# A change to a kernel

A Trainium2 kernel in Tile. Each change is traced through the code before it is run; then its result is given, and at the end why.

## The inputs

From the reference program:

~~~python
D_MODEL = 1024
BATCH = 1
SEQ = 512
DEPTH = 1
DILATED_GROUPS = ((128, 1), (512, 4), (2048, 16))
N_ATT_GROUPS = 3
ATT_HEADS_PER_GROUP = 4
ATT_HEAD_DIM = 128
ATT_WIDTH = N_ATT_GROUPS * ATT_HEADS_PER_GROUP * ATT_HEAD_DIM
ATT_OUT_WIDTH = ATT_HEADS_PER_GROUP * ATT_HEAD_DIM
ATT_Q_BLOCK = 128
ROPE_THETA = 500000.0
ROPE_DIMS = ATT_HEAD_DIM // 4
MLSTM_HEADS = 4
MLSTM_WIDTH = D_MODEL
MLSTM_HEAD_DIM = MLSTM_WIDTH // MLSTM_HEADS
MLSTM_CHUNK = 64
CONV_WIDTH = 4
D_FF = ((8 * D_MODEL // 3 + 127) // 128) * 128
RMS_EPS = 1e-6
COL_SIZES = (ATT_WIDTH, ATT_WIDTH, ATT_WIDTH, 2 * MLSTM_WIDTH, MLSTM_WIDTH, MLSTM_WIDTH,
             MLSTM_HEADS, MLSTM_HEADS, D_MODEL, D_MODEL)
IN_WIDTH = 3 * ATT_WIDTH + 4 * MLSTM_WIDTH + 2 * MLSTM_HEADS + 2 * D_MODEL
DEPTH_2 = 2
N_MIXERS = 2
N_HEADS = 16
HEAD_DIM = 64
N_KV_HEADS = 4
GROUP = N_HEADS // N_KV_HEADS
IDX_HEADS = 8
IDX_DIM = 64
TOPK_MAX = 256
Q_BLOCK = 128
ROPE_THETA_2 = 10000.0
CONV_WIDTH_2 = 3
def setup_inputs(seed=0):
    out = dict(first_inputs(seed))
    for name, value in second_inputs(seed + 1).items():
        if name != "x":
            out[name + "_2"] = value
    return out
def setup_inputs(seed=0):
    import zlib
    import numpy as np
    out = dict(_drawn_inputs(seed))
    spreads = {}
    factors = {'conv_b': 8.0,
     'mlstm_i_bias': 64.0,
     'ffn2_post_g': 3.201,
     'norm1_g_2': 6.359,
     'norm2_g_2': 8.0,
     'attn_q_norm_g_2': 8.0,
     'attn_k_norm_g_2': 8.0,
     'idx_k_ln_g_2': 8.0,
     'idx_k_ln_b_2': 8.0}
    for name, (base, spread) in spreads.items():
        noise = np.random.default_rng([zlib.crc32(name.encode()), seed]).standard_normal(out[name].shape)
        drawn = base * np.exp(spread * noise) if base else spread * noise
        out[name] = __import__('jax').numpy.asarray(drawn.astype(out[name].dtype))
    for name, factor in factors.items():
        out[name] = (out[name] * factor).astype(out[name].dtype)
    return out
~~~

## The kernel

This version passes the check below. Parts that the changes do not touch are left out, as marked.

~~~python
import math
from contextlib import ExitStack
import numpy as np
import concourse.bass as bass
import concourse.tile as tile
from concourse import mybir
from concourse._compat import with_exitstack
F32 = mybir.dt.float32
F32R = mybir.dt.float32r
BF = mybir.dt.bfloat16
I32 = mybir.dt.int32
AF = mybir.ActivationFunctionType
ALU = mybir.AluOpType
AX = mybir.AxisListType
P = 128
S = 512
D = 1024
ND = D // P
NT = S // P
DFF = 2816
EPS = 1e-6
NEG = -1e30
STAGES = ("ffn1", "mix", "ffn2", "dsa", "ffn3", "conv", "ffn4")
MIX_COLS = {}
# ... lines 25 to 29 left out
DSA_COLS = {"q": 0, "k": 1024, "v": 1280, "qi": 1536, "ki": 2048, "wi": 2112}
C_ID, C_INV, C_PERM, C_ZSEL, C_EXP, C_MASK, C_ROPC, C_ROPS, C_END = (
    0, 128, 130, 258, 458, 714, 1866, 2378, 2890)
C_KEEP = C_PERM
# ... lines 34 to 60 left out
class Weights:
    NRAW, NHL = 3, 4
    def __init__(self, nc, raw_pool, hl_pool, plan):
        self.nc, self.rp, self.hp = nc, raw_pool, hl_pool
        self.units = []
        self.chunks = []
        for key, src, kt, cols, subs in plan:
            self.chunks.append((src, kt, cols, len(self.units) + len(subs)))
            for s in subs:
                self.units.append((key, len(self.chunks) - 1, s))
        self.raw = {}
        self.parts = {}
        self.n_load = self.n_split = self.n_take = self.n_done = 0
        self.pool_lo = False
    def _load(self):
        src, kt, cols, _ = self.chunks[self.n_load]
        t = self.rp.tile([P, kt, cols], F32, tag="raw", name=f"raw{self.n_load}")
        self.nc.sync.dma_start(t, src)
        self.raw[self.n_load] = t
        self.n_load += 1
    def _loads(self):
        whole = 0
        if self.n_split < len(self.units):
            whole = self.units[self.n_split][1]
        else:
            whole = len(self.chunks)
        while self.n_load < min(len(self.chunks), whole + self.NRAW):
            self._load()
    def pump(self, most=None):
# ... lines 90 to 93 left out
        while self.n_split < limit:
# ... lines 95 to 98 left out
            hi = self.hp.tile(shape, F32R, tag="whi", name=f"whi{self.n_split}")
            lo = self.hp.tile(shape, F32R, tag="wlo", name=f"wlo{self.n_split}")
# ... lines 101 to 106 left out
    def take(self, key):
        if self.n_split <= self.n_take:
            self.pump()
        assert self.units[self.n_take][0] == key, (self.units[self.n_take][0], key)
        got = self.parts.pop(self.n_take)
        self.n_take += 1
        return got
    def done(self, n=1):
        self.n_done += n
        self.pump()
def chunk_T(key, w, k0, kt, c0, cols):
    src = w[k0 * P:(k0 + kt) * P, c0:c0 + cols].rearrange("(k p) c -> p k c", p=P)
    subs = [(0, kt, c, min(c + P, cols)) for c in range(0, cols, P)]
    return (key, src, kt, cols, subs)
def chunk_N(key, w, k0, kt, c0, cols):
    src = w[k0 * P:(k0 + kt) * P, c0:c0 + cols].rearrange("(k p) c -> p k c", p=P)
    subs = [(k, k + 2, 0, cols) for k in range(0, kt, 2)]
    return (key, src, kt, cols, subs)
HALVES = ((0, 12), (12, 10))
def plan_ffn(n, wg, wu, wd):
    plan = []
    for t0, nt in HALVES:
        for c in range(t0, t0 + nt, 2):
            plan.append(chunk_T(n, wg, 0, ND, c * P, 256))
            plan.append(chunk_T(n, wu, 0, ND, c * P, 256))
        for c in range(0, D, 256):
            plan.append(chunk_T(n, wd, t0, nt // 2, c, 256))
            plan.append(chunk_T(n, wd, t0 + nt // 2, nt // 2, c, 256))
    return plan
def plan_mix(A):
    w = A["w_in"][0]
    C = MIX_COLS
    plan = []
    for g in range(3):
        plan += [chunk_N("mix", w, k, 4, C["v"] + 512 * g, 512) for k in (0, 4)]
    for hh in range(4):
        for n in ("q", "k"):
            plan += [chunk_T("mix", w, 0, ND, C[n] + 512 * g + P * hh, P) for g in range(3)]
    def qk(n):
        return [chunk_T("mix", w, 0, ND, C["qk"] + o + 256 * n, 256) for o in (0, 1024)]
    plan += [chunk_T("mix", w, 0, ND, C["ga"] + 256 * n, 256) for n in range(4)]
    plan += qk(0)
    for g in range(2):
        plan += [chunk_N("mix", w, k, 4, C["vm"] + 512 * g, 512) for k in (0, 4)]
    for n in range(1, 4):
        plan += qk(n)
    plan += [chunk_T("mix", A["w_att_branch"][0], 0, 4, P * d, 256) for d in range(0, ND, 2)]
    for n in range(4):
        plan.append(chunk_T("mix", w, 0, ND, C["om"] + 256 * n, 256))
    for d in range(0, ND, 2):
        plan.append(chunk_T("mix", w, 0, ND, C["gm"] + P * d, 256))
        plan.append(chunk_T("mix", A["w_mlstm_branch"][0], 0, ND, P * d, 256))
    for d in range(0, ND, 2):
        plan.append(chunk_T("mix", A["w_out"][0], 0, ND, P * d, 256))
    return plan
def plan_dsa(A):
    w = A["attn_w_in_2"][0]
    C = DSA_COLS
    plan = [chunk_T("dsa", w, 0, ND, C["qi"] + 256 * c, 256) for c in range(2)]
    plan.append(chunk_T("dsa", w, 0, ND, C["ki"], 72))
    plan += [chunk_T("dsa", w, 0, ND, C["k"], 256), chunk_T("dsa", w, 0, ND, C["v"], 256)]
    plan += [chunk_T("dsa", w, 0, ND, C["q"] + 256 * c, 256) for c in range(4)]
    plan += [chunk_T("dsa", A["attn_w_out_2"][0], 0, ND, 256 * c, 256) for c in range(4)]
    return plan
def plan_conv(A):
    w = A["conv_w_in_2"][0]
    plan = []
    for d in range(0, ND, 2):
        for n in (1, 2, 0):
            plan.append(chunk_T("conv", w, 0, ND, D * n + P * d, 256))
    plan += [chunk_T("conv", A["conv_w_out_2"][0], 0, ND, 256 * c, 256) for c in range(4)]
    return plan
@with_exitstack
def body(ctx: ExitStack, tc: tile.TileContext, A: dict, consts: bass.AP, out: bass.AP,
# ... lines 181 to 184 left out
    cp = ctx.enter_context(tc.tile_pool(name="cst", bufs=1))
    bp = ctx.enter_context(tc.tile_pool(name="big", bufs=1))
    rawp = ctx.enter_context(tc.tile_pool(name="raw", bufs=Weights.NRAW))
    hlp = ctx.enter_context(tc.tile_pool(name="hl", bufs=Weights.NHL))
    tp = ctx.enter_context(tc.tile_pool(name="tmp", bufs=4))
    sp = ctx.enter_context(tc.tile_pool(name="side", bufs=2))
    sp1 = ctx.enter_context(tc.tile_pool(name="side1", bufs=2))
    cl = ctx.enter_context(tc.tile_pool(name="col", bufs=8))
    pmm = ctx.enter_context(tc.tile_pool(name="pmm", bufs=4, space=bass.MemoryType.PSUM))
    pbg = ctx.enter_context(tc.tile_pool(name="pbg", bufs=1, space=bass.MemoryType.PSUM))
    uniq = [0]
    def nm(s):
        uniq[0] += 1
        return f"{s}_{uniq[0]}"
    def big(tag, dt=F32, shape=(P, S)):
        return bp.tile(list(shape), dt, tag=tag, name=nm(tag))
    def tmp(shape=(P, S), dt=F32):
        return tp.tile(list(shape), dt, tag="t", name=nm("t"))
    def side(tag, shape, dt=F32):
        return sp.tile(list(shape), dt, tag=tag, name=nm(tag))
    def colt(shape=(P, 4)):
        return cl.tile(list(shape), F32, tag="col", name=nm("col"))
    def pm():
        return pmm.tile([P, S], F32, tag="mm", name=nm("mm"))
    def pb(tag):
        return pbg.tile([P, 1024], F32, tag=tag, name=nm(tag))
    plan = []
# ... lines 212 to 225 left out
    W = Weights(nc, rawp, hlp, plan)
# ... lines 227 to 231 left out
    cst = cp.tile([P, C_KEEP], F32, tag="cst", name="cst")
    nc.scalar.dma_start(cst, consts[:, 0:C_KEEP])
    ident = cst[:, C_ID:C_ID + P]
    masks = cp.tile([P, 1152], BF, tag="masks", name="masks")
    nc.gpsimd.dma_start(masks, consts[:, C_MASK:C_MASK + 1152])
    dram = ctx.enter_context(tc.tile_pool(name="dram", bufs=1, space=bass.MemoryType.DRAM))
    inv_col, sgn_col = cst[:, C_INV:C_INV + 1], cst[:, C_INV + 1:C_INV + 2]
    W.pump()
    ones = cp.tile([P, P], F32, tag="ones", name="ones")
    nc.vector.memset(ones, 1.0)
    mhalf = cp.tile([P, 4], F32, tag="mhalf", name="mhalf")
    nc.vector.memset(mhalf, -0.5)
    rowsA = tmp((P, P))
    at = 0
# ... lines 246 to 263 left out
    gb = cp.tile([P, 1], F32, tag="gb", name="gb")
# ... lines 265 to 267 left out
    cA = cp.tile([P, P], F32, tag="cA", name="cA")
    cB = cp.tile([P, P], F32, tag="cB", name="cB")
    for rows, cols in ((rowsA, cA), (rowsB, cB)):
        ps = pm()
        nc.tensor.transpose(ps[:, :P], rows, ident)
        nc.vector.tensor_copy(cols, ps[:, :P])
    def gcol(n, d, n_cols=1):
        c = colA[n] + d
        return cA[:, c:c + n_cols]
    half_post = {}
    for n in ("ffn1_post_g", "ffn2_post_g"):
        half_post[n] = cp.tile([P, ND], F32, tag="h" + n, name="h" + n)
        nc.vector.tensor_scalar(half_post[n], gcol(n, 0, ND), 0.5, None, op0=ALU.mult)
    X = [big(f"X{d}") for d in range(ND)]
    table = [None]
    def act(o, i, f, **kw):
        want = "nle" if f in (AF.Exp, AF.Ln) else "silu" if f == AF.Silu else "sig" if f == AF.Sigmoid else "sin" if f == AF.Sin else None
        if want is not None and want != table[0]:
            if want == "nle":
                nc.scalar.preload_act_table_set("natural_log_exp_and_others")
            table[0] = want
        nc.scalar.activation(o, i, f, **kw)
    csilu = cp.tile([P, ND], F32, tag="csilu", name="csilu")
    act(csilu, cB[:, 64:72], AF.Silu)
    class Sums:
        def __init__(self, tag):
            self.tag = tag
            self.n = 0
        def add(self, t, final, eng=None):
            if self.n == 0:
                self.acc = side("acc", (P, S))
                nc.scalar.activation(self.acc, t, AF.Square)
            else:
                sq = side("sq", (P, S))
                nc.scalar.activation(sq, t, AF.Square)
                if final:
                    self.sq = sq
                else:
                    (eng or nc.vector).tensor_tensor(self.acc, self.acc, sq, op=ALU.add)
            self.n += 1
        def columns(self):
            ps = self.ps = pb("A")
            for i, t in enumerate((self.acc, self.sq)):
                for j in range(NT):
                    nc.tensor.matmul(ps[:, P * j:P * (j + 1)], t[:, P * j:P * (j + 1)], ones,
                                     start=(i == 0 and j == 0), stop=(i == 1), skip_group_check=True)
            v, y, z = colt(), colt(), colt()
            nc.vector.tensor_scalar(v, ps[:, 0:S:P], 1.0 / D, EPS, op0=ALU.mult, op1=ALU.add)
# ... lines 316 to 320 left out
        def spread(self):
            ps = self.ps
            for j in range(NT):
                nc.tensor.matmul(ps[:, S + P * j:S + P * (j + 1)], self.r[:, j:j + 1].to_broadcast([P, P]),
                                 ident, start=True, stop=True)
            return ps[:, S:2 * S]
        def rstd(self):
            self.columns()
            return self.spread()
    def mm3(ps, whi, wlo, hhi, hlo, start, stop):
        nc.tensor.matmul(ps, whi, hhi, start=start, stop=False)
        nc.tensor.matmul(ps, whi, hlo, start=False, stop=False)
        nc.tensor.matmul(ps, wlo, hhi, start=False, stop=stop)
    side_work = []
    slow_work = []
    deferred = []
    def step():
        todo, deferred[:] = deferred[:], []
        for f in todo:
            f()
        if side_work:
            try:
                next(side_work[0])
            except StopIteration:
                side_work.pop(0)
    n_slow = [0]
    def slow_step():
        n_slow[0] += 1
        for _ in range(2 if n_slow[0] % 6 == 0 else 1):
            if slow_work and not side_work:
                try:
                    next(slow_work[0])
                except StopIteration:
                    slow_work.pop(0)
    def finish_side():
        while side_work or deferred:
            step()
    def one_T(key, rhs, m=P):
        hi, lo = W.take(key)
        ps = pm()
        n = len(rhs)
        for k in range(n):
            mm3(ps[:m], hi[:, k, :], lo[:, k, :], rhs[k][0], rhs[k][1], k == 0, k == n - 1)
        return ps
    def proj_T(key, n, rhs, evac, group=0, m=P, late=None, got=None):
        K = len(rhs)
        if group:
            parts = [W.take(key) for _ in range(group)]
            pss = [pm() for _ in range(group)]
            cut = K - 3
            for k in range(cut):
                for (hi, lo), ps in zip(parts, pss):
                    mm3(ps, hi[:, k, :], lo[:, k, :], rhs[k][0], rhs[k][1], k == 0, False)
            for c, ((hi, lo), ps) in enumerate(zip(parts, pss)):
                for k in range(cut, K):
                    mm3(ps, hi[:, k, :], lo[:, k, :], rhs[k][0], rhs[k][1], False, k == K - 1)
                if late is None:
                    evac(c, ps)
                else:
                    if c == 0:
                        late.columns()
                    if c == group - 2:
                        got(late.spread())
                        for b in range(c):
                            evac(b, pss[b])
                    if c >= group - 2:
                        evac(c, ps)
                W.done()
        for c in range(group, n):
            ps = one_T(key, rhs, m)
            step()
            evac(c, ps)
            W.done()
            slow_step()
    def proj_N(key, kt, lhs, evac, mids=()):
        pss = [pm() for _ in range(NT)]
        for k0 in range(0, kt, 2):
            hi, lo = W.take(key)
            order = [(k, j) for k in range(k0, k0 + 2) for j in range(NT)]
            if k0 + 2 == kt:
                order = [(k, j) for j in range(NT) for k in range(k0, k0 + 2)]
            for k, j in order:
                ahi, alo = lhs(k, j)
                s, e = k == 0, k == kt - 1
                nc.tensor.matmul(pss[j], ahi, hi[:, k - k0, :], start=s, stop=False)
                nc.tensor.matmul(pss[j], ahi, lo[:, k - k0, :], start=False, stop=False)
                nc.tensor.matmul(pss[j], alo, hi[:, k - k0, :], start=False, stop=e)
                if e and j < len(mids) and mids[j]:
# ... lines 409 to 414 left out
        W.done()
    def split(hi, lo, src):
        nc.scalar.copy(hi, src)
        nc.vector.tensor_tensor(lo, src, hi.bitcast(F32), op=ALU.subtract)
    def h_tiles():
        return [(big(f"H{d}", F32R), big(f"L{d}", F32R)) for d in range(ND)]
    xs = [None]
    def x_done(d):
        if d == 0:
            xs[0] = Sums("x")
        xs[0].add(X[d], d == ND - 1, nc.gpsimd if d < 5 else nc.vector)
    def gain_only(n):
        H = h_tiles()
        def make(d):
            hi, lo = H[d]
            g = gcol(n, d)
            nc.scalar.activation(hi, X[d], AF.Copy, scale=g)
            nc.vector.scalar_tensor_tensor(lo, X[d], g, hi.bitcast(F32), op0=ALU.mult, op1=ALU.subtract)
        return H, make
    def to_sbuf(ps, tag):
        t = big(tag)
        nc.scalar.copy(t, ps)
        return t
    def normed(gains, shift=None):
        H = h_tiles()
        R = xs[0].rstd()
# ... lines 441 to 456 left out
    def ffn(key, H, late, down):
        R = None
        def got(ps):
            nonlocal R
            R = to_sbuf(ps, "R")
# ... lines 462 to 464 left out
            def evac(c, ps):
                q, up, i = c // 4, (c % 4) // 2, c % 2
                if not up:
                    s = tmp()
                    if late is not None:
                        nc.vector.tensor_tensor(s, ps, R, op=ALU.mult)
                        act(s, s, AF.Silu)
                    else:
                        act(s, ps, AF.Silu)
                    sil[2 * q + i] = s
                else:
                    s = sil.pop(2 * q + i)
                    nc.vector.tensor_tensor(s, s, ps, op=ALU.mult)
                    if late is not None:
                        nc.gpsimd.tensor_tensor(s, s, R, op=ALU.mult)
                    split(*acts[2 * q + i], s)
# ... lines 481 to 495 left out
    def post_norm(F, sums, gains, make=None):
        R = sums.rstd()
        Rs = to_sbuf(R, "R")
        for d in range(ND):
            if d % 2:
                nc.gpsimd.tensor_tensor(F[d], F[d], Rs, op=ALU.mult)
            else:
                nc.vector.tensor_tensor(F[d], F[d], R, op=ALU.mult)
            nc.vector.scalar_tensor_tensor(X[d], F[d], gains(d), X[d], op0=ALU.mult, op1=ALU.add)
            if make:
                make(d)
            x_done(d)
    def ffn_block1(n, H, following):
        F = [None] * ND
        sums = Sums("f")
        def down(half, d, ps):
            if half == 0:
                F[d] = big(f"F{d}")
                nc.scalar.copy(F[d], ps)
            else:
                nc.vector.tensor_tensor(F[d], F[d], ps, op=ALU.add)
                sums.add(F[d], d == ND - 1, nc.gpsimd if d < 5 else nc.vector)
# ... lines 518 to 520 left out
        H, make = gain_only(following) if following else (None, None)
# ... lines 522 to 524 left out
    arow = cp.tile([P, P], F32, tag="arow", name="arow")
    modc = cp.tile([P, 96], F32, tag="modc", name="modc")
    gsc = cp.tile([P, 4, ND], F32, tag="gsc", name="gsc")
    def modulation(layers=(0, 1)):
        todo = [(layer, cg, k) for layer in layers for cg in range(8) for k in range(ND)]
        loaded = {}
        def load(i):
            if i < len(todo):
                layer, cg, k = todo[i]
                loaded[i] = side("ada_w", (P, 768))
                nc.gpsimd.dma_start(loaded[i], A["ada_w_2"][layer, k * P:(k + 1) * P, 768 * cg:768 * (cg + 1)])
        waiting = []
        def reduce(layer, cg, acc):
            ps = pb("A")
            nc.tensor.matmul(ps[0:1, 0:512], ones[:, 0:1], acc[:, 0:512], start=True, stop=True)
            nc.tensor.matmul(ps[0:1, 512:768], ones[:, 0:1], acc[:, 512:768], start=True, stop=True)
            for h in range(2):
                row = side("sq", (P, S))
                nc.scalar.copy(row[0:1, 0:384], ps[0:1, 384 * h:384 * (h + 1)])
                r0 = 48 * layer + 6 * cg + 3 * h
                nc.sync.dma_start(arow[r0:r0 + 3, :], row[0:1, 0:384])
        load(0)
        for i, (layer, cg, k) in enumerate(todo):
            load(i + 1)
            w = loaded.pop(i)
            if k == 0:
                acc = sp1.tile([P, 768], F32, tag="wide", name=nm("wide"))
# ... lines 552 to 554 left out
            if k == 1 and waiting:
                reduce(*waiting.pop())
            if k == ND - 1:
                waiting.append((layer, cg, acc))
            yield
        while waiting:
            reduce(*waiting.pop())
    def modulation_end():
        br = tmp((96, P))
        nc.sync.dma_start(br, A["ada_b_2"].rearrange("l (r p) -> (l r) p", p=P))
        nc.vector.tensor_tensor(br, arow[0:96], br, op=ALU.add)
        ps = pm()
        nc.tensor.transpose(ps[:, 0:96], br, ident[0:96, 0:96])
        nc.vector.tensor_copy(modc, ps[:, 0:96])
        for layer in range(2):
            for i, n in enumerate(("norm1_g_2", "norm2_g_2")):
                sc = modc[:, 48 * layer + 24 * i + 8:48 * layer + 24 * i + 16]
                nc.vector.scalar_tensor_tensor(gsc[:, 2 * layer + i, :], sc, 1.0,
                                               gcol(n, ND * layer, ND), op0=ALU.add, op1=ALU.mult)
    def mod(layer, what, d):
        c = 48 * layer + 8 * what + d
        return modc[:, c:c + 1]
    def ada_norm(layer, i):
        return normed(lambda d: gsc[:, 2 * layer + i, d:d + 1], lambda d: mod(layer, 3 * i, d))
    def gated(layer, i):
        def add(d, ps):
            nc.vector.scalar_tensor_tensor(X[d], ps, mod(layer, 3 * i + 2, d), X[d], op0=ALU.mult,
                                           op1=ALU.add)
        return add
    final_stage = stages[-1]
    def give(d):
        ps = pb("B")
        for j in range(NT):
            nc.tensor.transpose(ps[:, P * j:P * (j + 1)], X[d][:, P * j:P * (j + 1)], ident)
        o = tmp((P, NT, P))
        nc.scalar.copy(o, ps[:, 0:S])
        nc.sync.dma_start(out[0, :, P * d:P * (d + 1)].rearrange("(j p) c -> p j c", p=P), o)
    def ffn_block2(key, layer, is_last):
        H = ada_norm(layer, 1)
        add = gated(layer, 1)
        def down(half, d, ps):
            add(d, ps)
            if half:
                if is_last:
                    give(d)
                else:
                    x_done(d)
        ffn(key, H, None, down)
    def conv_block(layer):
        H = ada_norm(layer, 0)
        add = gated(layer, 0)
        Z = [(big(f"U{2 * i}", F32R), big(f"U{2 * i + 1}", F32R)) for i in range(ND)]
        hold = {}
        def evac(c, ps):
            dp, what, i = c // 6, (c % 6) // 2, c % 2
            d = 2 * dp + i
            if what == 0:
                hold[i] = tmp()
                nc.scalar.copy(hold[i], ps)
            elif what == 1:
                t = hold[i]
                nc.vector.tensor_tensor(t, t, ps, op=ALU.mult)
                y = tmp()
                c0 = colA["conv_w_2"]
                w = [cA[:, c0 + ND * j + d:c0 + ND * j + d + 1] for j in range(3)]
                nc.scalar.activation(y, t, AF.Copy, scale=w[2])
                nc.vector.scalar_tensor_tensor(y[:, 1:], t[:, :S - 1], w[1], y[:, 1:], op0=ALU.mult, op1=ALU.add)
                nc.vector.scalar_tensor_tensor(y[:, 2:], t[:, :S - 2], w[0], y[:, 2:], op0=ALU.mult, op1=ALU.add)
                hold[i] = y
            else:
                y = hold.pop(i)
                nc.vector.tensor_tensor(y, y, ps, op=ALU.mult)
                split(*Z[d], y)
        proj_T("conv", 24, H, evac, group=4)
        def evac_out(d, ps):
            add(d, ps)
            x_done(d)
        proj_T("conv", ND, Z, evac_out)
    def rstd_wide(out, v, t, scale, bias):
        act(t, v, AF.Ln, scale=scale, bias=bias)
        act(out, t, AF.Exp, scale=-0.5)
    def mixer(H, following):
        xsum = xs[0]
        keep = dram.tile([ND, P, S], F32, name="keep_x")
# ... lines 639 to 643 left out
        acol = cp.tile([P, NT, 4], F32, tag="acol", name="acol")
        gates_out = {}
        def gate_rows():
# ... lines 647 to 669 left out
            M = t2[0:4]
# ... lines 671 to 684 left out
        rcol = cp.tile([P, 2, 4], F32, tag="rcol", name="rcol")
        def norms():
            norm["R"] = R = to_sbuf(xsum.spread(), "R")
            nc.vector.tensor_copy(rcol[:, 0], xsum.r)
            ps = pb("B")
            for r in range(4):
                nc.tensor.transpose(ps[:, P * r:P * (r + 1)], R[:, r:S:4], ident)
            nc.vector.tensor_copy(rcol[:, 1], ps[:, 0:S:P])
# ... lines 693 to 698 left out
        R = norm["R"]
# ... lines 700 to 706 left out
        ps = pm()
# ... lines 708 to 713 left out
        QK = {}
        def att_heads(hh):
# ... lines 716 to 735 left out
            def transposed(pr):
                ps = pb("B")
                for b in range(6):
                    nc.tensor.transpose(ps[:, P * b:P * (b + 1)], pr[:, P * b:P * (b + 1)], ident)
                pt = sp1.tile([P, 768], F32, tag="wide", name=nm("wide"))
                nc.scalar.copy(pt, ps[:, 0:768])
                return ps[:, 768:896], pt
            def values(r, ps, pt):
                vs = [va[0, x] for x in range(4)] + [va[1, r], va[2, r]]
                for b, v in enumerate(vs):
                    nc.tensor.matmul(ps, v[:, vc], pt[:, P * b:P * (b + 1)], start=(b == 0), stop=(b == 5))
                hi, lo = att[hh]
                nc.scalar.copy(hi[:, r:S:4], ps)
                nc.vector.tensor_tensor(lo[:, r:S:4], ps, hi.bitcast(F32)[:, r:S:4], op=ALU.subtract)
# ... lines 750 to 762 left out
            def evac(c, ps, hh=hh):
                t = QK[hh][c]
                nc.vector.tensor_tensor(t.rearrange("p (r n) -> p n r", r=4), ps.rearrange("p (n r) -> p n r", r=4),
                                        R.rearrange("p (n r) -> p n r", r=4), op=ALU.mult)
                x1 = t[0:32]
                t1, t2 = side("acc", (P, S)), side("sq", (P, S))
                nc.vector.stream_shuffle(t2[0:32], x1, [(i + 16) % 32 for i in range(32)])
                nc.gpsimd.tensor_tensor(t1[0:32], x1, ropc[0:32], op=ALU.mult)
                nc.gpsimd.tensor_tensor(t2[0:32], t2[0:32], rops[0:32], op=ALU.mult)
                nc.vector.tensor_tensor(x1, t1[0:32], t2[0:32], op=ALU.add)
# ... lines 773 to 776 left out
        def evac_ga(d, ps):
            part[d] = big(f"X{d}")
            nc.vector.tensor_tensor(part[d], ps, R, op=ALU.mult)
        proj_T("mix", ND, H, evac_ga)
        def att_gates():
            for d in range(ND):
                act(part[d], part[d], AF.Sigmoid)
                if d % 4 == 3:
                    yield
        side_work.append(att_gates())
        qk = {}
        def qk_tile(n, i, is_k):
            o = 4 * n + i + 2 * is_k
            return big(f"U{o}" if o < 12 else f"U{o + 8}")
        def evac_qk(n):
            def evac(c, ps):
                is_k, i = c // 2, c % 2
                t = 8 * is_k + 2 * n + i
                x, y = tmp(), qk_tile(n, i, is_k)
                w = [cB[:, 16 * j + t:16 * j + t + 1] for j in range(4)]
                b = gcol("conv_b", t)
                nc.vector.tensor_tensor(x, ps, R, op=ALU.mult)
                nc.scalar.activation(y, x, AF.Identity, scale=w[3], bias=b)
                for sh in (1, 2, 3):
                    nc.vector.scalar_tensor_tensor(y[:, sh:], x[:, :S - sh], w[3 - sh], y[:, sh:],
                                                   op0=ALU.mult, op1=ALU.add)
                qk[n, is_k, i] = y
# ... lines 804 to 831 left out
            def score(ps, o, j):
                for i in range(2):
                    nc.tensor.matmul(ps[:, o:o + S - P * j], k[i][:, P * j:P * (j + 1)], q[i][:, P * j:],
                                     start=(i == 0), stop=(i == 1))
            def weigh(t, ps):
                nc.vector.scalar_tensor_tensor(t, ps, 1.0 / 16.0, t, op0=ALU.mult, op1=ALU.mult)
# ... lines 838 to 894 left out
        def sig(c, ps):
            s = gated_by[c] = tmp()
            nc.vector.tensor_tensor(s, ps, R, op=ALU.mult)
            act(s, s, AF.Sigmoid)
        proj_T("mix", ND, att, lambda d, ps: nc.vector.tensor_tensor(part[d], part[d], ps, op=ALU.mult))
        finish_side()
        ML = [None] * ND
        def evac_o(d, ps):
            n, i = d // 2, d % 2
            s = tmp()
            nc.vector.tensor_tensor(s, ps, R, op=ALU.mult)
            act(s, s, AF.Sigmoid)
            nc.vector.tensor_tensor(s, s, ml_raw[n][i], op=ALU.mult)
            tags = [(0, 1), (1, 1)] if i == 0 else [(0, 0), (1, 0)]
            def tag(j, is_k):
                o = 4 * n + j + 2 * is_k
                return f"U{o}" if o < 12 else f"U{o + 8}"
            ML[d] = (big(tag(*tags[0]), F32R), big(tag(*tags[1]), F32R))
            split(*ML[d], s)
# ... lines 914 to 917 left out
            def evac_ml(c, ps):
                d = dp + c
                s = gated_by.pop(c)
                nc.vector.tensor_tensor(s, s, ps, op=ALU.mult)
                e = nc.vector if d >= ND - 2 else nc.gpsimd
                e.tensor_tensor(part[d], part[d], s, op=ALU.add)
# ... lines 924 to 929 left out
        F = [None] * ND
        sums = Sums("y")
        def evac_out(d, ps):
            F[d] = big(f"F{d}")
            nc.scalar.copy(F[d], ps)
            sums.add(F[d], d == ND - 1, nc.gpsimd if d < 5 else nc.vector)
        proj_T("mix", ND, merged, evac_out, group=4)
        H, make = gain_only(following) if following else (None, None)
# ... lines 938 to 940 left out
    def angles():
# ... lines 942 to 954 left out
        for o, turn, add in ((cos, 0.25, math.pi / 2), (sin, 0.0, 0.0)):
# ... lines 956 to 968 left out
        trig["cos"], trig["sin"] = cos, sin
    def newton(y, v, scale, t):
        nc.vector.tensor_tensor(t, y, y, op=ALU.mult)
        nc.vector.scalar_tensor_tensor(t, v, -0.5 * scale, t, op0=ALU.mult, op1=ALU.mult)
        nc.vector.scalar_tensor_tensor(y, t, 1.5, y, op0=ALU.add, op1=ALU.mult)
    def dsa_block(layer):
        some = sp1.tile([P, 768], F32, tag="wide", name="dsa_consts")
        nc.scalar.dma_start(some[:, 0:C_MASK - C_ZSEL], consts[:, C_ZSEL:C_MASK])
        H = ada_norm(layer, 0)
        cos, sin = trig["cos"], trig["sin"]
        W.pool_lo = True
        wscale = 8.0 ** -0.5 * 64.0 ** -0.5
        def rope(raw, n=P, then=None):
            t = tmp()[0:n]
            for a in range(0, n, 64):
                nc.sync.dma_start(t[a:a + 32], raw[a + 32:a + 64])
                nc.sync.dma_start(t[a + 32:a + 64], raw[a:a + 32])
            nc.gpsimd.tensor_tensor(raw, raw, cos[0:n], op=ALU.mult)
            def rest():
                nc.gpsimd.tensor_tensor(t, t, sin[0:n], op=ALU.mult)
                nc.vector.tensor_tensor(raw, raw, t, op=ALU.add)
                if then:
                    deferred.append(then)
            deferred.append(rest)
        QI = [big(f"U{i}") for i in range(4)]
        kiA, kiB = big("U4"), big("U5")
        KZ = [(big(f"U{6 + 2 * g}"), big(f"U{7 + 2 * g}")) for g in range(4)]
        for a, b in [(kiA, kiB)] + KZ:
            nc.gpsimd.memset(a[64:128], 0.0)
            nc.gpsimd.memset(b[0:64], 0.0)
        def evac_qi(c, ps):
            nc.scalar.copy(QI[c], ps)
            rope(QI[c])
        proj_T("dsa", 4, H, evac_qi, group=4)
        wcol = cp.tile([P, P], F32, tag="arow", name="wcol")[:, 0:8 * NT].rearrange("p (j h) -> p j h", h=8)
        def evac_ki(c, ps):
            raw = big("F4")
            nc.scalar.copy(raw[0:72], ps[0:72])
            x = raw[0:64]
            def rest():
                pw = pm()
                for j in range(NT):
                    nc.tensor.transpose(pw[:, 72 * j:72 * (j + 1)], raw[0:72, P * j:P * (j + 1)], ident[0:72, 0:72])
                p1 = pm()
                nc.tensor.matmul(p1[0:64], ones[0:64, 0:64], x, start=True, stop=True)
                nc.vector.scalar_tensor_tensor(x, p1[0:64], -1.0 / 64, x, op0=ALU.mult, op1=ALU.add)
                nc.vector.tensor_scalar(wcol, pw[:, 0:288].rearrange("p (j c) -> p j c", c=72)[:, :, 64:72],
                                        wscale, None, op0=ALU.mult)
                v, y = side("sq", (P, S))[0:64], side("sq", (P, S))[0:64]
                nc.scalar.activation(v, x, AF.Square)
                def more():
                    p2 = pm()
                    nc.tensor.matmul(p2[0:64], ones[0:64, 0:64], v, start=True, stop=True)
                    nc.vector.tensor_scalar(v, p2[0:64], 1.0 / 64, EPS, op0=ALU.mult, op1=ALU.add)
                    act(y, v, AF.Ln)
                    act(y, y, AF.Exp, scale=-0.5)
                    newton(y, v, 1.0, side("acc", (P, S))[0:64])
                    nc.vector.tensor_tensor(x, x, y, op=ALU.mult)
                    nc.vector.tensor_scalar(x, x, cB[0:64, 74:75], cB[0:64, 75:76], op0=ALU.mult, op1=ALU.add)
                    def last():
                        nc.scalar.copy(kiA[0:64], x)
                        nc.scalar.copy(kiB[64:128], x)
                    rope(x, 64, last)
                deferred.append(more)
            deferred.append(rest)
        proj_T("dsa", 1, H, evac_ki, m=72)
        sel = [None] * NT
        sel_t = big("U22", BF, (P, 2, S))
        sel_u = big("U23", BF, (P, 2, S))
        sel[0] = masks[:, 896:1024]
        TAKEN = -3e38
        def select(j):
            n = P * (j + 1)
            sc = big(f"F{j}")
            for h in range(0, 8, 2):
                ps = pb("A")
                for i in range(2):
                    nc.tensor.matmul(ps[:, S * i:S * i + n], QI[h // 2][:, P * j:P * (j + 1)],
                                     (kiA, kiB)[i][:, 0:n], start=True, stop=True)
                for i in range(2):
                    w = wcol[:, j, h + i:h + i + 1]
                    t = side("sq", (P, S))
                    nc.scalar.activation(t[:, 0:n], ps[:, S * i:S * i + n], AF.Relu)
                    if h + i == 0:
                        nc.vector.tensor_scalar(sc[:, 0:n], t[:, 0:n], w, None, op0=ALU.mult)
                    else:
                        nc.vector.scalar_tensor_tensor(sc[:, 0:n], t[:, 0:n], w, sc[:, 0:n], op0=ALU.mult,
                                                       op1=ALU.add)
                if h % 4 == 2:
                    yield
            dg = sc[:, P * j:n]
            nc.gpsimd.affine_select(dg, dg, pattern=[[-1, P]], base=0, channel_multiplier=1,
                                    compare_op=ALU.is_ge, fill=NEG)
            for i in range(16):
                m8 = colt((P, 8))
                nc.vector.max(m8, sc[:, 0:n])
                nc.vector.match_replace(sc[:, 0:n], m8, sc[:, 0:n], TAKEN)
                if i % (6 - j) == 5 - j:
                    yield
            sel[j] = sel_t[:, j - 1] if j < 3 else sel_u[:, 0]
            nc.vector.tensor_scalar(sel[j][:, 0:n], sc[:, 0:n], -2e38, NEG, op0=ALU.is_gt, op1=ALU.mult)
        ss = pb("B")
        zsel = some[:, 0:200].rearrange("p (t h) -> p t h", h=20)
        kexp = [some[0:4, C_EXP - C_ZSEL + P * t:C_EXP - C_ZSEL + P * (t + 1)] for t in range(2)]
        def squares(t, ps, start, stop):
            sq = side("acc", (P, S))
            nc.scalar.activation(sq, ps, AF.Square)
            deferred.append(lambda: nc.tensor.matmul(ss[0:20, 0:S] if t >= 2 else ss[0:20, S:2 * S], zsel[:, t, :],
                                                     sq, start=start, stop=stop))
        kraw = [big("F5"), big("F0")]
        def evac_k(c, ps):
            nc.scalar.activation(kraw[c], ps, AF.Copy, scale=cB[:, 73:74])
            squares(c, ps, c == 0, c == 1)
            if c == 0:
                return
            def rest():
                v, y = tmp()[0:4], tmp()[0:4]
                nc.vector.tensor_scalar(v, ss[0:4, S:2 * S], 1.0 / 64, EPS, op0=ALU.mult, op1=ALU.add)
                act(y, v, AF.Ln)
                act(y, y, AF.Exp, scale=-0.5)
                newton(y, v, 1.0, tmp()[0:4])
                def more():
                    for t in range(2):
                        p1 = pm()
                        nc.tensor.matmul(p1, kexp[t], y, start=True, stop=True)
                        o = kraw[t]
                        nc.vector.tensor_tensor(o, o, p1, op=ALU.mult)
                        def last(t=t, o=o):
                            for i, (a, b) in ((0, KZ[2 * t]), (1, KZ[2 * t + 1])):
                                nc.scalar.copy(a[0:64], o[64 * i:64 * i + 64])
                                nc.scalar.copy(b[64:128], o[64 * i:64 * i + 64])
                        rope(o, then=last)
                deferred.append(more)
            deferred.append(rest)
        proj_T("dsa", 2, H, evac_k)
        V = [big("F6"), big("F7")]
        def evac_v(c, ps):
            raw = tmp()
            nc.scalar.copy(raw, ps)
            def rest():
                pt = pm()
                for j in range(NT):
                    nc.tensor.transpose(pt[:, P * j:P * (j + 1)], raw[:, P * j:P * (j + 1)], ident)
                for jj in range(2):
                    nc.scalar.copy(V[jj].rearrange("p (j c) -> p j c", j=2)[:, :, P * c:P * (c + 1)],
                                   pt[:, 256 * jj:256 * (jj + 1)].rearrange("p (j c) -> p j c", j=2))
            deferred.append(rest)
        proj_T("dsa", 2, H, evac_v)
        for j in (1, 2, 3):
            side_work.append(select(j))
        Q = [big(f"U{14 + i}") for i in range(8)]
        def evac_q(c, ps):
            nc.scalar.activation(Q[c], ps, AF.Copy, scale=cB[:, 72:73])
            squares(2 + c, ps, c == 0, c == 7)
            rope(Q[c])
        proj_T("dsa", 8, H, evac_q)
        step()
        step()
        rows = tmp()
        nc.scalar.copy(rows[0:20], ss[0:20, 0:S])
        ps = pm()
        for j in range(NT):
            nc.tensor.transpose(ps[:, 20 * j:20 * (j + 1)], rows[0:20, P * j:P * (j + 1)], ident[0:20, 0:20])
        v, rq, t = tmp(), big("R", F32, (P, 80)), tmp()
        nc.vector.tensor_scalar(v[:, 0:80], ps[:, 0:80], 1.0 / 64, EPS, op0=ALU.mult, op1=ALU.add)
        act(t[:, 0:80], v[:, 0:80], AF.Ln)
        act(rq, t[:, 0:80], AF.Exp, scale=-0.5)
        newton(rq, v[:, 0:80], 1.0, t[:, 0:80])
        nc.vector.tensor_scalar(rq, rq, -(64.0 ** -0.5), None, op0=ALU.mult)
        O = [(big(f"H{i}", F32R), big(f"L{i}", F32R)) for i in range(8)]
        units = [(j, hp) for j in range(NT) for hp in range(8)]
        probs, trans = {}, {}
        def scores(u):
# ... lines 1142 to 1144 left out
            for i in range(2):
                ps = pm()
                nc.tensor.matmul(ps[:, 0:n], Q[hp][:, P * j:n], KZ[hp // 2][i][:, 0:n], start=True, stop=True)
                pss.append(ps)
            prs = []
            for i in range(2):
                pr = side(("acc", "sq")[i], (P, S))[:, 0:n]
                m, l = colt((P, 1)), colt((P, 1))
                c = 20 * j + 4 + 2 * hp + i
                nc.vector.tensor_tensor_reduce(pr, pss[i][:, 0:n], sel[j][:, 0:n], rq[:, c:c + 1], 3e38, ALU.add,
                                               ALU.min, m)
                act(pr, pr, AF.Exp, scale=-1.0, bias=m, accum_out=l)
                nc.vector.reciprocal(l, l)
                nc.gpsimd.tensor_scalar(pr, pr, l, 0.0, op0=ALU.mult, op1=ALU.add)
                prs.append(pr)
            probs[u] = prs
        def transposed(u):
            j, hp = units[u]
            n = P * (j + 1)
            ps = pb("AB"[u % 2])
            trans[u] = []
            for i, pr in enumerate(probs.pop(u)):
                for b in range(j + 1):
                    nc.tensor.transpose(ps[:, S * i + P * b:S * i + P * (b + 1)], pr[:, P * b:P * (b + 1)], ident)
                pt = side("ada_w", (P, 768)) if i else sp1.tile([P, 768], F32, tag="wide", name=nm("wide"))
                nc.scalar.copy(pt[:, 0:n], ps[:, S * i:S * i + n])
                trans[u].append(pt)
        def values(u):
            j, hp = units[u]
            pts = trans.pop(u)
            ob = pm()
            kv = hp // 2
            for b in range(j + 1):
# ... lines 1178 to 1184 left out
        for u in range(len(units) + 2):
            if u < len(units):
                while sel[units[u][0]] is None:
                    step()
                scores(u)
            if 0 <= u - 2:
                values(u - 2)
            if 0 <= u - 1 < len(units):
                transposed(u - 1)
            step()
        W.pool_lo = False
        add = gated(layer, 0)
        def evac_out(d, ps):
            add(d, ps)
            x_done(d)
        proj_T("dsa", ND, O, evac_out, group=4)
    pre = {"ffn1": "ffn1_pre_g", "mix": "mix_pre_g", "ffn2": "ffn2_pre_g"}
    H, make = gain_only(pre[stages[0]]) if stages[0] in pre else (None, None)
    for d in range(ND):
        ps = pm()
        for j in range(NT):
            nc.tensor.transpose(ps[:, P * j:P * (j + 1)], xn[j, d // 4][:, P * (d % 4):P * (d % 4 + 1)], ident)
# ... lines 1207 to 1210 left out
    mod_layers = [0, 1] if any(s in stages for s in STAGES[3:]) else []
    if "ffn1" not in stages:
        for _ in modulation(mod_layers):
            pass
    for n, st in enumerate(stages):
        following = pre.get(stages[n + 1]) if n + 1 < len(stages) else None
        if st in ("ffn1", "ffn2"):
            if mod_layers and "ffn1" in stages:
                if st == "ffn2" and "dsa" in stages:
                    slow_work.append(angles())
                slow_work.append(modulation([mod_layers.pop(0)]))
            H = ffn_block1(st, H, following)
        elif st == "mix":
            H = mixer(H, following)
        elif st == "dsa":
            if "ffn1" not in stages:
                modulation_end()
# ... lines 1228 to 1247 left out
_INS = ['x', 'ffn1_pre_g', 'ffn1_w_gate', 'ffn1_w_up', 'ffn1_w_down', 'ffn1_post_g', 'mix_pre_g',
# ... lines 1249 to 1254 left out
def build(inputs, first=0, last=len(STAGES)):
    import concourse.bacc as bacc
    nc = bacc.Bacc("TRN2", target_bir_lowering=False, num_devices=1)
    arrays, A = {}, {}
    for name in _INS:
        a = np.ascontiguousarray(inputs[name])
        arrays[f"in_{name}_dram"] = a
        A[name] = nc.dram_tensor(f"in_{name}_dram", a.shape, mybir.dt.from_np(a.dtype), kind="ExternalInput").ap()
    arrays["consts_dram"] = shape_constants()
    consts = nc.dram_tensor("consts_dram", arrays["consts_dram"].shape, F32, kind="ExternalInput").ap()
    out = nc.dram_tensor("out_0_dram", (1, S, D), F32, kind="ExternalOutput").ap()
    with tile.TileContext(nc) as tc:
        body(tc, A, consts, out, first, last)
    return nc, arrays
def kernel(**inputs):
    from concourse.bass_utils import run_bass_kernel_spmd
    nc, arrays = build(inputs)
    r = run_bass_kernel_spmd(nc, [arrays], core_ids=[0])
    return r.results[0]["out_0_dram"]
~~~

## The check

Each version is built for the chip and then run in the instruction-level simulator with its race detector on. The run must end, and the outputs must be finite and agree with the reference within bounds. A version can fail by a data race, a semaphore race, a deadlock, NaN or inf, wrong values, a read of memory that it has not written, or a refusal by the build. The simulator fills memory that was never written with NaN and refuses most reads of bytes that still belong to an earlier tile. Tile gives a tile its slot at its first write; tiles of one tag take their slots in the order in which the code first writes them, while other ready work may be reordered; a deadlock over slots is found when the kernel is built.

## Change 1, to the kernel above

~~~diff
--- before.py
+++ after.py
@@ -162,10 +162,11 @@
 def plan_dsa(A):
     w = A["attn_w_in_2"][0]
     C = DSA_COLS
-    plan = [chunk_T("dsa", w, 0, ND, C["qi"] + 256 * c, 256) for c in range(2)]
-    plan.append(chunk_T("dsa", w, 0, ND, C["ki"], 72))
-    plan += [chunk_T("dsa", w, 0, ND, C["k"], 256), chunk_T("dsa", w, 0, ND, C["v"], 256)]
+    plan = [chunk_T("dsa", w, 0, ND, C["ki"], 72)]
+    plan += [chunk_T("dsa", w, 0, ND, C["qi"] + 256 * c, 256) for c in range(2)]
+    plan.append(chunk_T("dsa", w, 0, ND, C["k"], 256))
     plan += [chunk_T("dsa", w, 0, ND, C["q"] + 256 * c, 256) for c in range(4)]
+    plan.append(chunk_T("dsa", w, 0, ND, C["v"], 256))
     plan += [chunk_T("dsa", A["attn_w_out_2"][0], 0, ND, 256 * c, 256) for c in range(4)]
     return plan
 def plan_conv(A):
@@ -334,15 +335,17 @@
     side_work = []
     slow_work = []
     deferred = []
+    pace = [1]
     def step():
         todo, deferred[:] = deferred[:], []
         for f in todo:
             f()
-        if side_work:
-            try:
-                next(side_work[0])
-            except StopIteration:
-                side_work.pop(0)
+        for _ in range(pace[0]):
+            if side_work:
+                try:
+                    next(side_work[0])
+                except StopIteration:
+                    side_work.pop(0)
     n_slow = [0]
     def slow_step():
         n_slow[0] += 1
@@ -370,10 +373,11 @@
             cut = K - 3
             for k in range(cut):
                 for (hi, lo), ps in zip(parts, pss):
-                    mm3(ps, hi[:, k, :], lo[:, k, :], rhs[k][0], rhs[k][1], k == 0, False)
+                    mm3(ps[:hi.shape[2]], hi[:, k, :], lo[:, k, :], rhs[k][0], rhs[k][1], k == 0, False)
             for c, ((hi, lo), ps) in enumerate(zip(parts, pss)):
                 for k in range(cut, K):
-                    mm3(ps, hi[:, k, :], lo[:, k, :], rhs[k][0], rhs[k][1], False, k == K - 1)
+                    mm3(ps[:hi.shape[2]], hi[:, k, :], lo[:, k, :], rhs[k][0], rhs[k][1], False, k == K - 1)
+                step()
                 if late is None:
                     evac(c, ps)
                 else:
@@ -999,7 +1003,7 @@
         def evac_qi(c, ps):
             nc.scalar.copy(QI[c], ps)
             rope(QI[c])
-        proj_T("dsa", 4, H, evac_qi, group=4)
+        ready = []
         wcol = cp.tile([P, P], F32, tag="arow", name="wcol")[:, 0:8 * NT].rearrange("p (j h) -> p j h", h=8)
         def evac_ki(c, ps):
             raw = big("F4")
@@ -1028,16 +1032,19 @@
                     def last():
                         nc.scalar.copy(kiA[0:64], x)
                         nc.scalar.copy(kiB[64:128], x)
+                        ready.append(True)
                     rope(x, 64, last)
                 deferred.append(more)
             deferred.append(rest)
-        proj_T("dsa", 1, H, evac_ki, m=72)
+        proj_T("dsa", 5, H, lambda c, ps: evac_qi(c - 1, ps) if c else evac_ki(c, ps), group=4)
         sel = [None] * NT
         sel_t = big("U22", BF, (P, 2, S))
         sel_u = big("U23", BF, (P, 2, S))
         sel[0] = masks[:, 896:1024]
         TAKEN = -3e38
         def select(j):
+            while not ready:
+                yield
             n = P * (j + 1)
             sc = big(f"F{j}")
             for h in range(0, 8, 2):
@@ -1054,8 +1061,7 @@
                     else:
                         nc.vector.scalar_tensor_tensor(sc[:, 0:n], t[:, 0:n], w, sc[:, 0:n], op0=ALU.mult,
                                                        op1=ALU.add)
-                if h % 4 == 2:
-                    yield
+                yield
             dg = sc[:, P * j:n]
             nc.gpsimd.affine_select(dg, dg, pattern=[[-1, P]], base=0, channel_multiplier=1,
                                     compare_op=ALU.is_ge, fill=NEG)
@@ -1063,8 +1069,7 @@
                 m8 = colt((P, 8))
                 nc.vector.max(m8, sc[:, 0:n])
                 nc.vector.match_replace(sc[:, 0:n], m8, sc[:, 0:n], TAKEN)
-                if i % (6 - j) == 5 - j:
-                    yield
+                yield
             sel[j] = sel_t[:, j - 1] if j < 3 else sel_u[:, 0]
             nc.vector.tensor_scalar(sel[j][:, 0:n], sc[:, 0:n], -2e38, NEG, op0=ALU.is_gt, op1=ALU.mult)
         ss = pb("B")
@@ -1073,8 +1078,10 @@
         def squares(t, ps, start, stop):
             sq = side("acc", (P, S))
             nc.scalar.activation(sq, ps, AF.Square)
-            deferred.append(lambda: nc.tensor.matmul(ss[0:20, 0:S] if t >= 2 else ss[0:20, S:2 * S], zsel[:, t, :],
-                                                     sq, start=start, stop=stop))
+            def add():
+                nc.tensor.matmul(ss[0:20, 0:S] if t >= 2 else ss[0:20, S:2 * S], zsel[:, t, :], sq,
+                                 start=start, stop=stop)
+            deferred.append(lambda: deferred.append(add))
         kraw = [big("F5"), big("F0")]
         def evac_k(c, ps):
             nc.scalar.activation(kraw[c], ps, AF.Copy, scale=cB[:, 73:74])
@@ -1082,7 +1089,7 @@
             if c == 0:
                 return
             def rest():
-                v, y = tmp()[0:4], tmp()[0:4]
+                v, y = tmp()[0:4], sp1.tile([P, 768], F32, tag="wide", name=nm("wide"))[0:4, 0:S]
                 nc.vector.tensor_scalar(v, ss[0:4, S:2 * S], 1.0 / 64, EPS, op0=ALU.mult, op1=ALU.add)
                 act(y, v, AF.Ln)
                 act(y, y, AF.Exp, scale=-0.5)
@@ -1099,8 +1106,16 @@
                                 nc.scalar.copy(b[64:128], o[64 * i:64 * i + 64])
                         rope(o, then=last)
                 deferred.append(more)
-            deferred.append(rest)
+            deferred.append(lambda: deferred.append(lambda: deferred.append(rest)))
+        for j in (1, 2, 3):
+            side_work.append(select(j))
+        pace[0] = 4
         proj_T("dsa", 2, H, evac_k)
+        Q = [big(f"U{14 + i}") for i in range(8)]
+        def evac_q(c, ps):
+            nc.scalar.activation(Q[c], ps, AF.Copy, scale=cB[:, 72:73])
+            squares(2 + c, ps, c == 0, c == 7)
+            rope(Q[c])
         V = [big("F6"), big("F7")]
         def evac_v(c, ps):
             raw = tmp()
@@ -1113,17 +1128,8 @@
                     nc.scalar.copy(V[jj].rearrange("p (j c) -> p j c", j=2)[:, :, P * c:P * (c + 1)],
                                    pt[:, 256 * jj:256 * (jj + 1)].rearrange("p (j c) -> p j c", j=2))
             deferred.append(rest)
+        proj_T("dsa", 8, H, evac_q)
         proj_T("dsa", 2, H, evac_v)
-        for j in (1, 2, 3):
-            side_work.append(select(j))
-        Q = [big(f"U{14 + i}") for i in range(8)]
-        def evac_q(c, ps):
-            nc.scalar.activation(Q[c], ps, AF.Copy, scale=cB[:, 72:73])
-            squares(2 + c, ps, c == 0, c == 7)
-            rope(Q[c])
-        proj_T("dsa", 8, H, evac_q)
-        step()
-        step()
         rows = tmp()
         nc.scalar.copy(rows[0:20], ss[0:20, 0:S])
         ps = pm()
@@ -1135,6 +1141,7 @@
         act(rq, t[:, 0:80], AF.Exp, scale=-0.5)
         newton(rq, v[:, 0:80], 1.0, t[:, 0:80])
         nc.vector.tensor_scalar(rq, rq, -(64.0 ** -0.5), None, op0=ALU.mult)
+        pace[0] = 1
         O = [(big(f"H{i}", F32R), big(f"L{i}", F32R)) for i in range(8)]
         units = [(j, hp) for j in range(NT) for hp in range(8)]
         probs, trans = {}, {}
@@ -1193,6 +1200,7 @@
                 transposed(u - 1)
             step()
         W.pool_lo = False
+        finish_side()
         add = gated(layer, 0)
         def evac_out(d, ps):
             add(d, ps)
~~~

### Trace

1. The diff, hunk by hunk.
- `plan_dsa`: unit order becomes ki (1), qi (4), k (2), q (8), v (2), out (8).
- `step`: runs `next` up to `pace[0]` times, with `pace = [1]`.
- `proj_T` group: outputs become `ps[:hi.shape[2]]`, and a `step()` is added before each grouped `evac`. This touches PSUM tag `mm`, 4 slots.
- ki joins the qi group: `proj_T("dsa", 5, ..., group=4)`, with a `ready` list.
- `select`: waits for `ready` and yields more often. It touches PSUM `A`, side `sq`, `col`, and F1 to F3.
- `squares`: the matmul into `ss` (PSUM `B`) comes one step later than before, so side `acc` is held longer.
- `evac_k.rest`: `y` moves to tag `wide`, and `rest` is two steps later.
- Order becomes k, q, v; `select` is queued before k; two `step()` calls go; `pace` is 4, then 1; `finish_side()` is added.

2. Weight order. `take` asserts only the key, which is "dsa" throughout, so it would not itself catch a wrong order. Calls take 5 units (ki, qi0 to qi3), then k 2, q 8, v 2, out 8. The lambda sends c=0 to `evac_ki` and c=1..4 to `evac_qi(0..3)`. Order and plan agree. Four units are taken before the first `done`, and `NHL` is 4, so the weight slots suffice. `pump`'s limit is partly left out.

3. The narrow group member. For ki, `subs` is `(0, 8, 0, 72)`, so `hi` has 72 columns and the output is `ps[:72]`. `evac_ki` reads `ps[0:72]`. The others have 128 columns. The five-wide call's last member goes through `one_T` with m=P, and that is a qi unit. Widths match.

4. Does the step inside the group deadlock on PSUM `mm`? `pss` holds all 4 slots. At c=0, `evac_ki` copies `ps[0:72]`, and slot 0 comes free. At c=1 the final matmuls of pss[1] come first, then `step()` runs `rest`: `pw = pm()` takes slot 0, and `p1 = pm()` finds pw, pss[1], pss[2] and pss[3] live. Its first write precedes, in code, `nc.scalar.copy(QI[c], ps)`, which frees pss[1].
That copy needs only pss[1]'s finished matmuls and QI[0], not p1. The `wcol` read of `pw` also needs only the transposes. Both are ready work that may go ahead of the blocked p1 matmul, and neither makes a new `mm` tile. pss[2] and pss[3] can finish too. So p1 has a way to a slot; there is no cycle, only a dependence on reordering.

5. Rest of the ki chain. At c=2, `more` makes p2; pw and p1 have had their last reads, so a slot is available. At c=3 the rope's `rest` runs. At c=4 `last` copies kiA and kiB and sets `ready`. Side `sq` is held twice (v, y) from c=1 to c=2; no other `sq` tile is made there, since `select` is not queued yet. Tag `t`: at most the QI rope tile and the x rope tile, 2 of 4.

6. Other grouped calls get the new `step()`. It runs only `deferred` and `side_work`. The mixer calls `finish_side()` before its last printed group, and the new `finish_side()` empties both before the DSA output group. The grouped calls inside `ffn`, and those among the mixer's left-out lines, cannot be settled here.

7. Order on `ss`. Number steps after `evac_k(1)`: s1..s8 are q0..q7, s9 and s10 are v0 and v1. k0's lambda runs at k1's step, its `add` (start) at s1. k1's lambda is s1, its `add` (stop) s2. `rest` goes through s1 and s2 and runs at s3, after both adds. For q7: lambda s9, `add` with stop at s10, before `rows` copies `ss[0:20, 0:S]`. Does removing the two `step()` calls lose the last add? No: the v steps carry it. The k sums use bank 1 of `B` and the q sums bank 0, so a start in one leaves the other's bits alone; the Trainium skill's PSUM page puts the cleared region at one 2 KiB bank.

8. Side `acc`, 2 slots. sq_c is written at `evac` c and last read two steps later, before `evac` c+2 makes its tile. So k0, k1, q0: k0's add is s1, q0's tile follows. Never more than 2. `scores` makes its first after s10, when q7's add is issued.

9. Tag `wide`, 2 slots. `some` is read by zsel until s10, and `y` lives from s3 to s4. That fills both, and the next `wide` tile is made by `transposed(0)`, after the last read of `some`. `y[0:4, 0:S]` is written by the Ln before newton or kexp reads it.

10. Tag `t`, 4 slots. At s4, `more` makes two rope tiles beside q2's: 3. After the v projection: `raw` of v1 (its `rest` is still deferred), `rows`, `v`, `t`: exactly 4. v0's raw was read at s10 and q7's rope tile at s9. The next holder would need a fifth only after the first `step()` of the attention loop, which reads `raw`. It closes with no slot to spare.

11. Producers before attention. v1's `rest` writes V at the `step()` ending u=0; `values(0)` runs at u=2. k's rope ends at s5 and KZ is filled at s6, before `scores(0)`. q7's rope ends at s9. F1 to F3 (select), F4, F5/F0 and F6/F7 are disjoint.

12. `select`. It needs 21 `next` calls per j (20 yields, one end). The 12 steps at pace 4 give 48: j=1 ends at 21, j=2 at 42, j=3 has its 4 score yields and 2 rounds done. PSUM `A` is therefore finished before `transposed` uses it. The remaining rounds run in the loop, and `while sel[...] is None: step()` covers u=24. `ready` was set at c=4, so no spin. Its `sq` tiles are used up between yields, leaving scores' two live `pr` untouched.

13. Weighing. The riskiest new access is the p1 matmul of step 4, closed by `nc.scalar.copy(QI[c], ps)` and the `wcol` read both being ready without it. The four `t` tiles of step 10 come next and fit. No printed line shows a wrong order or an unwritten read. The forecast is that the version passes, with slot pressure at build as the remaining doubt.

Verdict before the run: it passes the check (chance of passing: 80 in 100).

### Result

The version deadlocked.

~~~text
DeadlockException: Deadlock detected!
Tile mm_1175_10522 (needed by I-10523, InstMatmult from kernel.py::1017) is waiting for a slot of tag 'mm' of pool 'pmm' (bufs=4); all of that tag's slots are held by mm_1170_10428, mm_1171_10429, mm_1172_10430, mm_1174_10517.
If the tiles on a line above must be live at the same time, raise bufs= for their tag or give some of them another tag.
  line 1279, in kernel: nc, arrays = build(inputs)
  line 1274, in build: with tile.TileContext(nc) as tc:
~~~

## Trying a fix

`mm_1175` at line 1017 is `p1` in `evac_ki`'s `rest`. Its holders are `pss[1]` to `pss[3]` (`mm_1170`, `mm_1171`, `mm_1172`) and `pw` (`mm_1174`). The added `step()` before grouped `evac` runs `rest` at c=1, while those three outputs are unread. `pw` takes the slot that ki freed. Its reader, the `wcol` write, follows on VectorE an operation that reads `p1`. The copy that frees `pss[1]` follows on ScalarE `Square` of `x`, which needs that same operation. The message agrees that neither read went ahead, so step 4's escape by reordering fails. The repair must read `pw` before `p1` is first written. Moving the `wcol` write there suffices and keeps the grouped `step()`. Other printed deferred bodies that call `pm()` run beside one ungrouped output, or, like `more`, need one slot.

~~~diff
--- before.py
+++ after.py
@@ -1014,9 +1014,9 @@
                 for j in range(NT):
                     nc.tensor.transpose(pw[:, 72 * j:72 * (j + 1)], raw[0:72, P * j:P * (j + 1)], ident[0:72, 0:72])
+                nc.vector.tensor_scalar(wcol, pw[:, 0:288].rearrange("p (j c) -> p j c", c=72)[:, :, 64:72],
+                                        wscale, None, op0=ALU.mult)
                 p1 = pm()
                 nc.tensor.matmul(p1[0:64], ones[0:64, 0:64], x, start=True, stop=True)
                 nc.vector.scalar_tensor_tensor(x, p1[0:64], -1.0 / 64, x, op0=ALU.mult, op1=ALU.add)
-                nc.vector.tensor_scalar(wcol, pw[:, 0:288].rearrange("p (j c) -> p j c", c=72)[:, :, 64:72],
-                                        wscale, None, op0=ALU.mult)
                 v, y = side("sq", (P, S))[0:64], side("sq", (P, S))[0:64]
                 nc.scalar.activation(v, x, AF.Square)
~~~

`pw` now has its last read before `p1`'s first write, so `p1` and `pss[1]` to `pss[3]` make four without reordering. At c=2 `p2` joins only `pss[2]` and `pss[3]`. The moved line reads only the transposes and writes `wcol`, used later in `select`, so values stay. Counted in code order, `acc`, `sq` and `wide` peak at 2 and `t` at 4. The tight `t` count and later scheduling, hidden by this deadlock, are the remaining risk. Chance of passing: 86 in 100.

The patched version passed the check.

The run confirms that the moved read gives `p1` a slot; the patched version was not run on a chip. The patch cures the fault and keeps the whole change; the `x` subtraction now follows the `wcol` write in code. "The repair must read `pw` before `p1` is first written" is too strong: a free slot of another tag would serve too. The `t` count of 4 after the v projection, called tight in the try, is one too high. The transposes that read `rows` last are coded before the first write of `v`, so the live tiles there are `raw` of v1, `v` and `t`, three against four slots. No printed line needs the same mending.

## Why change 1 failed

The rule, where `tc.manual_schedule()` fixes each engine's order as in this kernel, is a count in code order: at a tile's first write, the tiles of its tag whose last read is coded later, behind that write or work that needs it, must leave it a slot. In this kernel `tc.manual_schedule()` fixes each engine's order, so a ready read coded behind a waiting operation on its engine is not moved ahead and frees no slot.

Before the change, `proj_T("dsa", 1, H, evac_ki, m=72)` stood alone, so `rest` ran beside one projection output: three tiles against `bufs=4`.

On a chip. The build stops while the instructions are being ordered, so no program exists and nothing reaches a chip.

The trace in hindsight. Step 4 went wrong. It listed the right four holders and the right waiting tile, then closed with "Both are ready work that may go ahead of the blocked p1 matmul". That other ready work may be reordered was taken to hold here, where `tc.manual_schedule()` fixes each engine's order. "pss[2] and pss[3] can finish too" and "there is no cycle" rested on it as well, since the last matmuls of both tiles are coded after `p1`'s matmul. Step 13 then rested the pass on the same line. Step 10 also miscounted, without effect on the result: its "exactly 4" and "no slot to spare" keep `rows` live beside `v`, although the last read of `rows` is coded before the first write of `v`, and step 13 repeats the four `t` tiles.

The code gave the warning: `p1 = pm()` follows `pw = pm()` inside a `step()` that comes before `evac(c, ps)`, with `pss = [pm() for _ in range(group)]` filling all four slots. Counting in code order gives five live tiles, and four in the patched version.

Step 5's count for `p2` holds in code order: `pss[2]`, `pss[3]` and `p2` make three. The count of `next` calls in step 12 also holds: 12 steps at pace 4 give 48.

To carry over. When a change runs deferred work inside a loop that already holds every slot of a tag, in a kernel whose engines `tc.manual_schedule()` holds to the written order, count in code order the tiles whose last read is still to come at each new tile's first write, and treat a count above `bufs` as a likely deadlock even if a later read looks free to move ahead.
